# A change to a kernel

A Trainium2 kernel in raw Bass. Each change is traced through the code before it is run; then its result is given, and at the end why.

## The inputs

From the reference program:

~~~python
D_MODEL = 2048
BATCH = 1
SEQ = 512
DEPTH = 1
CONV_WIDTH = D_MODEL // 2
CONV_KERNEL = 31
N_HEADS = 8
HEAD_DIM = D_MODEL // (4 * N_HEADS)
V_DIM = 2 * HEAD_DIM
ATTN_WIDTH = N_HEADS * V_DIM
QK_WIDTH = 2 * N_HEADS * HEAD_DIM
Q_BLOCK = 128
NORM_EPS = 1e-6
SPLITS = (CONV_WIDTH, CONV_WIDTH, CONV_WIDTH, QK_WIDTH, QK_WIDTH, ATTN_WIDTH, ATTN_WIDTH, D_MODEL, D_MODEL)
IN_WIDTH = 3 * CONV_WIDTH + 2 * QK_WIDTH + 2 * ATTN_WIDTH + 2 * D_MODEL
_first_inputs = first_inputs
_narrow_inputs = first_inputs
CTX_LEN = 256
GRID_W = 64
D_MIX = D_MODEL
D_GDN = D_MIX // 2
D_RWKV = D_MIX - D_GDN
GDN_HEAD = 128
GDN_HEADS = D_GDN // GDN_HEAD
RWKV_HEAD = 64
RWKV_HEADS = D_RWKV // RWKV_HEAD
CONV_K = 5
CHUNK = 64
LORA_W = 96
LORA_A = 96
EPS = 1e-6
GN_EPS = 64e-5
GDN_COLS = 4 * D_GDN + 4 * GDN_HEADS
RWKV_SHIFT_COLS = 3 * D_RWKV + 2 * LORA_W + 2 * LORA_A
RWKV_COLS = RWKV_SHIFT_COLS + D_RWKV
IN_COLS = GDN_COLS + RWKV_COLS
_first_inputs_2 = second_inputs
def setup_inputs(seed=0):
    out = dict(first_inputs(seed))
    for name, value in second_inputs(seed + 1).items():
        if name != "x":
            out[name + "_2"] = value
    return out
def setup_inputs(seed=0):
    import zlib
    import numpy as np
    out = dict(_drawn_inputs(seed))
    spreads = {}
    factors = {'gdn_a_log_2': 2.824,
     'gdn_norm_g_2': 2.85,
     'rwkv_k_k_2': 2.701,
     'rwkv_gn_g_2': 2.968,
     'rwkv_gn_b_2': 3.024}
    for name, (base, spread) in spreads.items():
        noise = np.random.default_rng([zlib.crc32(name.encode()), seed]).standard_normal(out[name].shape)
        drawn = base * np.exp(spread * noise) if base else spread * noise
        out[name] = jnp.asarray(drawn.astype(out[name].dtype))
    for name, factor in factors.items():
        out[name] = (out[name] * factor).astype(out[name].dtype)
    return out
~~~

## The kernel

This version passes the check below. Parts that the changes do not touch are left out, as marked.

~~~python
import math
from contextlib import ExitStack
import numpy as np
import concourse.bass as bass
from concourse import mybir
F32 = mybir.dt.float32
F32R = mybir.dt.float32r
ALU = mybir.AluOpType
ACT = mybir.ActivationFunctionType
AX = mybir.AxisListType
P = 128
D = 2048
# ... lines 13 to 15 left out
TC = 256
# ... lines 17 to 21 left out
CK = 31
# ... lines 23 to 28 left out
NCH = TA // C
NCC = TC // C
GH, GD = 8, 128
GK = 5
RH, RD = 16, 64
RP = RH // 2
# ... lines 35 to 42 left out
class Link:
    def __init__(self, eng, sem):
        self.eng, self.sem, self.base, self.n, self.i, self.per = eng, sem, 0, 0, None, 0
    def __call__(self, ins):
        ins.then_inc(self.sem, 1)
        self.n += 1
        at = self.base + self.n
        self.eng.wait_ge(self.sem, at if self.i is None else self.i * self.per + at)
# ... lines 51 to 55 left out
class Stage:
# ... lines 57 to 72 left out
    def sems(self, name, n):
        return [self.sem(f"{name}{k}") for k in range(n)]
# ... lines 75 to 93 left out
class Projection:
    def __init__(self, nc, st, hT, w):
# ... lines 96 to 98 left out
        self.w_in = st.sems("w_in", 2)
# ... lines 100 to 114 left out
    def multiply(self, pe, n):
# ... lines 116 to 118 left out
        for kt in range(KT):
            for term, (x, y) in enumerate(TERMS):
# ... lines 121 to 142 left out
class Opening:
# ... lines 144 to 147 left out
    def __init__(self, nc, st, k, x, w, c, vectors, xs, hT):
# ... lines 149 to 164 left out
        self.w_in, self.x_in = st.sems("w_in", self.ROOM), st.sems("x_in", TT)
# ... lines 166 to 254 left out
    def turn(self, pe, b):
# ... lines 256 to 266 left out
def opening(nc, k, a, proj, xs, hT):
    with Stage(nc, "open") as st:
        k.ident_ok = st.sem("ident_ok")
        m = Opening(nc, st, k, a["x"][0], a["w_ada_groups"], a["c_columns"], a["opening_vectors"], xs, hT)
        with nc.Block() as block:
# ... lines 272 to 283 left out
            def _(pe):
                for i in range(2 * m.PAIRS):
                    for q in range(m.QUARTERS):
                        m.multiply(pe, m.QUARTERS * i + q)
                    if i % 2 == 0:
                        m.turn(pe, i // 2)
# ... lines 290 to 314 left out
class Conv:
# ... lines 316 to 327 left out
    def load(self, sp):
        for ct in range(CT):
            sp.dma_start(self.taps[:, ct, :], self.conv_w[ct * P:(ct + 1) * P, :]).then_inc(self.s["loaded"], 16)
        for j, v in enumerate(self.vecs):
# ... lines 332 to 347 left out
    def taps_of(self, dve, proj, i, part):
        link, nc = self.link, self.nc
        acc, u = self.convT[:, i, :], self.up[:, i % 2]
        first, end = (1 + 5 * part if part else 0), min(CK, 6 + 5 * part)
# ... lines 352 to 355 left out
        for j in range(first, end):
# ... lines 357 to 371 left out
    def centre(self, dve, half):
        dve.wait_ge(self.s["mean_ok"], 1)
        at = self.convT[:, 4 * half:4 * half + 4]
        self.link(self.nc.vector.tensor_tensor(at, at, self.mean.unsqueeze(1).to_broadcast([P, 4, T]), ALU.subtract))
# ... lines 376 to 392 left out
    def normalise(self, dve, half):
# ... lines 394 to 396 left out
        at = self.convT[:, 4 * half:4 * half + 4]
        self.link(self.nc.vector.tensor_tensor(at, at, self.rstd.unsqueeze(1).to_broadcast([P, 4, T]), ALU.mult))
# ... lines 399 to 413 left out
class Attention:
# ... lines 415 to 435 left out
    def load(self, sp):
        for j, v in enumerate(self.lams):
# ... lines 438 to 569 left out
    def output(self, dve, proj, h):
        nc, link = self.nc, self.link
        dve.wait_ge(self.s["root"], h + 1)
        at = self.attnT[:, h, :]
        link(nc.vector.reciprocal(self.rstd[:], self.rstd[:]))
        link(nc.vector.tensor_tensor(at, self.ps_o[:], self.rstd[:], ALU.mult))
        link(nc.vector.tensor_scalar(at, at, self.gcol[:], None, ALU.mult))
        dve.wait_ge(proj.ev, TILES_HEAD * h + 6)
        link(nc.vector.tensor_tensor(at, at, self.az[:, h % 2, :], ALU.mult))
        dve.sem_inc(self.s["o_out"], 1)
class Modulator:
# ... lines 581 to 583 left out
    def __init__(self, nc, st, k, parts):
        self.nc, self.k = nc, k
        self.vectors = parts[0][0]
# ... lines 587 to 594 left out
        self.w_in, self.stored = st.sems("mw_in", 2), st.sem("mstored")
        self.blocks = [(w.rearrange("(g j p) c -> g p j c", p=P, j=self.GROUP), c, mod, rows)
                       for _, w, mod, rows, first, end in parts for c in range(first, end, self.COLS)]
        self.groups = len(self.blocks) * (KT // self.GROUP)
    def load_vectors(self, sp):
        sp.wait_ge(self.s["v_ok"], 2)
        for j, v in enumerate(self.vectors):
# ... lines 602 to 647 left out
class Gates:
    def __init__(self, nc, st, p1):
        self.nc, self.p1 = nc, p1
        self.out = st.sb("gout", [P, 2, T])
        self.stored = st.sems("gstored", 2)
# ... lines 653 to 790 left out
class Merge:
    CT, UNITS, ROOM = CW // P, 2 * (D // P), 4
    SLICE = 2
    def __init__(self, nc, st, pair, p1, w, xs, dest):
# ... lines 795 to 802 left out
        self.w_in, self.g_in, self.stored = st.sems("w_in", self.ROOM), st.sems("g_in", self.ROOM), st.sems("stored", 2)
# ... lines 804 to 828 left out
    def multiply(self, pe, m):
# ... lines 830 to 833 left out
        for kt in range(self.CT):
            if m < 2 and kt % self.SLICE == 0:
                pe.wait_ge(self.x_split, (j * self.CT + kt) // self.SLICE + 1)
            for n, (x, y) in enumerate(TERMS):
# ... lines 838 to 891 left out
class RowProduct:
# ... lines 893 to 895 left out
    def __init__(self, nc, st, pair, w):
# ... lines 897 to 900 left out
        self.w_in = st.sems("w_in", 2)
# ... lines 902 to 930 left out
    def multiply(self, pe, n):
# ... lines 932 to 935 left out
        for t in range(TT):
# ... lines 937 to 939 left out
            for kt in range(self.KQ):
                for term, (x, y) in enumerate(TERMS):
# ... lines 942 to 948 left out
class Middle:
    CT2 = TC // P
    TURN = 16
    def __init__(self, nc, st, k, w, a, mod1, mod2, x1, hT, hc, merged):
# ... lines 953 to 974 left out
        self.part_in = st.sems("part_in", w.PARTS)
# ... lines 976 to 983 left out
    def load_gate(self, sp):
        first = 2 * D
        for to, row in ((self.gate[:], self.mod1[0, first:first + D]), (self.part[:, 0], self.a["b_ada"][0, first:first + D]),
                        (self.part[:, 1], self.a["g_post"][0])):
            sp.dma_start(to, row.partition_broadcast(P)).then_inc(self.s["gate_in"], 16)
# ... lines 989 to 1104 left out
    def variance2(self, dve, t):
        dve.wait_ge(self.s["sq2"], t + 1)
        at = slice(t, t + 1)
        self.nc.vector.tensor_scalar(self.stat[:, 2, at], self.stat[:, 1, at], 1.0 / D, EPS, ALU.mult, ALU.add).then_inc(self.s["var2"], 1)
    def root2(self, act_e, t):
        act_e.wait_ge(self.s["var2"], t + 1)
        at = slice(t, t + 1)
        self.nc.scalar.activation(self.stat[:, 2, at], self.stat[:, 2, at], ACT.Sqrt).then_inc(self.s["root2"], 1)
    def normalise(self, dve, t):
        dve.wait_ge(self.s["root2"], t + 1)
        at = slice(t, t + 1)
        self.link(self.nc.vector.reciprocal(self.stat[:, 2, at], self.stat[:, 2, at]))
        self.nc.vector.tensor_scalar(self.x[:, t, :], self.y[:, t, :], self.stat[:, 2, at], None, ALU.mult).then_inc(self.s["normed"], 1)
# ... lines 1118 to 1120 left out
    def turn(self, pe):
# ... lines 1122 to 1148 left out
def middle(nc, k, a, mod1, mod2, x1, hT, hc, merged):
    with Stage(nc, "mid") as st:
# ... lines 1151 to 1153 left out
        with nc.Block() as block:
# ... lines 1155 to 1169 left out
            def _(pe):
# ... lines 1171 to 1177 left out
                m.turn(pe)
# ... lines 1179 to 1233 left out
class Closing:
    def __init__(self, nc, st, w, a, mod2, x1, out):
# ... lines 1236 to 1246 left out
        self.done = st.sems("done", 2)
    def load(self, sp):
        first = 2 * D
        sp.dma_start(self.gate[:], self.mod2[0, first:first + D].partition_broadcast(P)).then_inc(self.s["gate_in"], 16)
        sp.dma_start(self.gain[:], self.a["b_ada_2"][0, first:first + D].partition_broadcast(P)).then_inc(self.s["gate_in"], 16)
# ... lines 1252 to 1362 left out
of_kinds = lambda *kinds: [n for n, tile in enumerate(TILES2) if tile[0] in kinds]
# ... lines 1364 to 1371 left out
class Projection2:
    def __init__(self, nc, st, hT, hc, w):
# ... lines 1374 to 1377 left out
        self.w_in = st.sems("w_in", 2)
# ... lines 1379 to 1398 left out
    def multiply(self, pe, n):
# ... lines 1400 to 1403 left out
        for h, first, end in ((self.h[0], 0, T), (self.h[1], T, TA)):
            if end > TILES2[n][3]:
                continue
            for kt in range(KT):
                for term, (x, y) in enumerate(TERMS):
                    last = self.nc.tensor.matmul(self.ps[0:width, n % 3, first:end], self.wb[:, n % 2, x, kt, 0:width],
# ... lines 1410 to 1412 left out
class DeltaGates:
# ... lines 1414 to 1421 left out
    def load(self, sp):
        sp.wait_ge(self.s["zeroed"], 1)
        for d in range(2):
            for j, src in enumerate(self.sources):
# ... lines 1426 to 1442 left out
    def spread(self, pe, proj):
        pe.wait_ge(proj.ev, 1)
        pe.wait_ge(self.s["placed"], 1)
        for first, end in ((0, T), (T, TA)):
            last = self.nc.tensor.matmul(proj.ps[:, 0, first:end], self.place[:], self.flat[:, first:end], start=True, stop=True)
# ... lines 1448 to 1480 left out
    def add_up(self, dve, d):
        nc, link = self.nc, self.link
        RUN, RUNS = 16, C // 16
        rows = slice(32 * d, 32 * d + 32)
        v = self.gT[rows, :].rearrange("p (m n) -> p m n", n=RUN)
        at = lambda n, size: size - 1 - n if d else n
        for n in range(1, RUN):
            to, fr = v[:, :, at(n, RUN)], v[:, :, at(n - 1, RUN)]
            link(nc.vector.tensor_tensor(to, to, fr, ALU.add))
        v = self.gT[rows, :].rearrange("p (c b n) -> p c b n", b=RUNS, n=RUN)
        before = self.gx[rows, 0, 0:NCH * RUNS].rearrange("p (c b) -> p c b", b=RUNS)
        for b in range(1, RUNS):
            to, fr, run = before[:, :, at(b, RUNS)], before[:, :, at(b - 1, RUNS)], v[:, :, at(b - 1, RUNS), at(RUN - 1, RUN)]
            if b == 1:
                link(nc.vector.tensor_copy(to, run))
            else:
                link(nc.vector.tensor_tensor(to, fr, run, ALU.add))
# ... lines 1498 to 1500 left out
class ShortConv:
    def __init__(self, nc, st, p2, conv_w, out):
# ... lines 1503 to 1507 left out
        self.stored = st.sems("cv_stored", 3)
# ... lines 1509 to 1555 left out
class Shift:
    def __init__(self, nc, st, p2, mu):
# ... lines 1558 to 1562 left out
        self.stored = st.sems("mx_st", 3)
# ... lines 1564 to 1573 left out
    def pieces(self, tile):
# ... lines 1575 to 1583 left out
    def mix(self, pool, proj, n):
# ... lines 1585 to 1587 left out
        for p, rows, q in self.pieces(tile):
            r = slice(p, p + rows)
            gx, gd = (y[r, 0:T].rearrange("p (a b) -> p a b", b=GRID) for y in (x, dx))
            sub = lambda to, a, b: link(nc.gpsimd.tensor_tensor(to, a, b, ALU.subtract))
            def neg(to, a):
                pool.sem_inc(self.s["tick"], 1)
                link(nc.gpsimd.tensor_scalar(to, a, -1.0, None, ALU.mult))
# ... lines 1595 to 1622 left out
class InverseNorms:
    ROWS = 2 * GH + RH
# ... lines 1625 to 1637 left out
    def start(self, dve):
        nc, at = self.nc, self.ROWS - 1
# ... lines 1640 to 1642 left out
        link(nc.vector.memset(self.one[:, at:at + 1], 1.0))
        link(nc.vector.memset(self.two[0:RD, at - 1:at], 1.0))
        link(nc.vector.memset(self.two[RD:P, at:at + 1], 1.0))
# ... lines 1646 to 1666 left out
    def add(self, pe, n):
# ... lines 1668 to 1673 left out
        parts = [(0, T, 0, len(SUM2))]
        if tokens == TA:
            parts.append((T, TA, T if kind == "rk" else CO, 2 * GH))
        for first, end, at, tiles in parts:
            for g in range(self.GROUP):
# ... lines 1679 to 1683 left out
                last = self.nc.tensor.matmul(self.ps[self.ROWS * g:self.ROWS * (g + 1), first:end], pick, self.sq[:, g, at:at + end - first],
# ... lines 1685 to 1689 left out
    def fold_groups(self, pe):
        pe.wait_ge(self.s["taken"], 1)
        for first, end in ((0, T), (T, TA)):
            last = self.nc.tensor.matmul(self.ps[0:self.ROWS, first:end], self.fold[:], self.sq[:, 0, first:end], start=True, stop=True)
# ... lines 1694 to 1710 left out
class OutputGates:
    def __init__(self, nc, st, p2):
        self.nc, self.p2 = nc, p2
        self.out = st.sb("zout", [P, 2, T])
        self.stored = st.sems("z_st", 2)
# ... lines 1716 to 1725 left out
def second(nc, k, a, hT, hc, gates_scr, p2, norms):
    with Stage(nc, "in2") as st:
# ... lines 1728 to 1738 left out
        with nc.Block() as block:
# ... lines 1740 to 1753 left out
            def _(pool):
# ... lines 1755 to 1757 left out
                for n in MIX2:
                    shift.mix(pool, proj, n)
# ... lines 1760 to 1825 left out
R_PARTS = (("home", C, R_AT + 2 * C, NCH), ("read", R_AT + 3 * C, C, T // C), ("turn", R_AT + 4 * C, 2 * C, NCH),
           ("mix", R_AT + 6 * C, 2 * C, T // C))
R_COLS = R_AT + 8 * C
class DeltaPrep:
    ROWS = InverseNorms.ROWS
    def __init__(self, nc, st, k, p2, norms, gates_scr, g_scr, systems):
# ... lines 1832 to 1850 left out
        self.x_in, self.stored = st.sems("x_in", 3), st.sems("stored", 2)
# ... lines 1852 to 1859 left out
    def load(self, sp, i):
# ... lines 1861 to 1867 left out
        for j, width in enumerate((T, TA, TA)):
# ... lines 1869 to 2068 left out
    def __init__(self, st, name, room=None):
# ... lines 2070 to 2080 left out
        a, after = (slice(j, HC), slice(0, j)) if d else (slice(0, j + 1), slice(j + 1, HC))
# ... lines 2082 to 2103 left out
STEPS = [(T // C + i, NCH - 1 - i, False) for i in range(NCC)] + [(i, T // C - 1 - i, True) for i in range(T // C)]
# ... lines 2105 to 2109 left out
class RwkvPrep:
# ... lines 2111 to 2114 left out
    def __init__(self, nc, st, k, p2, norms, w_up, a_up, vectors, r_scr, v_scr, bonus, systems):
        self.norms_in = norms
        self.nc, self.k, self.p2, self.r_scr, self.v_scr, self.bonus_out, self.systems = nc, k, p2, r_scr, v_scr, bonus, systems
# ... lines 2118 to 2143 left out
        self.x_in, self.stored, self.bonus_st = st.sems("x_in", 3), st.sems("stored", 3), st.sems("bonus_st", 2)
# ... lines 2145 to 2150 left out
    def load_all(self, sp):
        sp.dma_start(self.inv[:], self.norms_in).then_inc(self.s["loaded"], 16)
        for d in range(2):
            for j, row in enumerate((OFF_R + 3 * GW, OFF_R + 3 * GW + 2 * LW)):
                sp.dma_start(self.low[:, j, d, :], self.p2[row + d * LW:row + (d + 1) * LW, :]).then_inc(self.s["loaded"], 16)
        sp.dma_start(self.vec[:], self.vectors).then_inc(self.s["loaded"], 16)
    def load(self, sp, i):
# ... lines 2158 to 2160 left out
        rows = lambda at: slice(at + i * P, at + (i + 1) * P)
# ... lines 2162 to 2164 left out
        for d in range(2):
            for j, w in enumerate(self.ups):
# ... lines 2167 to 2252 left out
    def mask(self, dve, i, d, name):
# ... lines 2254 to 2256 left out
        first = self.ob(i, d)[:, :, col:col + C]
        both = bass.AP(first.tensor, first.offset, [first.ap[0], first.ap[1], [other - col, 2], first.ap[2]])
# ... lines 2259 to 2319 left out
    def values_out(self, act_e, i):
# ... lines 2321 to 2325 left out
        act_e.dma_start(self.v_scr[:, :, i:i + 1].rearrange("c p q v -> p (c q) v"), self.vt[:]).then_inc(self.s["v_st"], 16)
# ... lines 2327 to 2331 left out
    def store(self, sp, i, d):
# ... lines 2333 to 2339 left out
        for name, col, width, n in R_PARTS:
            to = self.r_scr[name][:, d, :, i:i + 1].rearrange("c p q x -> p (c q) x")
            x = ob[:, 0:n, col:col + width]
            if name in ("home", "read"):
                sp.dma_start(to, x).then_inc(done, 16)
            elif d == 0:
                for c in (slice(0, n // 2), slice(n // 2, n)):
                    sp.dma_start(to[:, c], x[:, c]).then_inc(done, 16)
            else:
                for h in range(2):
                    sp.dma_start(to[64 - 64 * h:P - 64 * h], x[64 * h:64 * h + 64]).then_inc(done, 16)
# ... lines 2351 to 2359 left out
def rwkv_prep(nc, k, p2, norms, w_up, a_up, vectors, r_scr, v_scr, bonus, systems):
    with Stage(nc, "rprep") as st:
        m = RwkvPrep(nc, st, k, p2, norms, w_up, a_up, vectors, r_scr, v_scr, bonus, systems)
        solver = Solver(st, "s")
        with nc.Block() as block:
            @block.gpsimd
            def _(pool):
                link = Link(pool, solver.chain)
                for n, (batch, d) in enumerate(((0, 0), (0, 1), (1, 0), (1, 1))):
# ... lines 2369 to 2457 left out
class DeltaScan:
    H = GH // 2
    def __init__(self, nc, st, g_scr, systems, slots):
# ... lines 2461 to 2474 left out
        self.loaded, self.inv_in = st.sems("gloaded", 2), st.sems("ginv_in", 3)
# ... lines 2476 to 2485 left out
    def load_inverse(self, sp, k):
        if k >= 3:
            sp.wait_ge(self.s["vn_ok"], 2 * (k - 2))
        for d in range(2):
            mats = self.systems[d, 0:NCH * GH, :].rearrange("(c h) (s t) -> c s h t", h=GH, t=C)
            sp.dma_start(self.inv[64 * d:64 * d + 64, k % 3], mats[STEPS[k][d]]).then_inc(self.inv_in[k % 3], 16)
    def middle(self, pe, k):
        pe.wait_ge(self.inv_in[k % 3], 32 * (k // 3) + 32)
# ... lines 2494 to 2533 left out
    def state_outputs(self, pe, k, g):
        u, H = k % 2, self.H
        n = 2 * (k - NCC) + g
# ... lines 2537 to 2550 left out
    def advance(self, pe, k, g):
# ... lines 2552 to 2558 left out
        for h in range(H):
            for d, bank in enumerate((self.work[g], self.far)):
                r = slice(64 * d, 64 * d + 64)
                last = self.nc.tensor.matmul(bank[:, h * GD:(h + 1) * GD], self.tok[r, u, H * g + h, C + GD:C + 2 * GD],
                                             self.y[r, g, h, :], start=True, stop=True)
        last.then_inc(self.s["st_ok"], 1)
    def store(self, act_e, k):
        H = self.H
        for g in range(2):
            act_e.wait_ge(self.s["o_ok"], 2 * (k - NCC) + g + 1)
            for d in range(2):
                r = slice(64 * d, 64 * d + 64)
                self.nc.scalar.activation(self.slots[STEPS[k][d]][r, H * g * GD:H * (g + 1) * GD], self.po[r, :],
                                          ACT.Copy).then_inc(self.s["o_out"], 1)
    def to_middle(self, act_e, k):
        act_e.wait_ge(self.s["mid_ps"], k + 1)
        for d in range(2):
            own = quarter(d, d)[0]
            self.nc.scalar.activation(self.mid[own], self.px[own], ACT.Copy).then_inc(self.s["mid_ok"], 1)
    def complete(self, act_e, k):
        act_e.wait_ge(self.s["off_ps"], k + 1)
        for d in range(2):
            own, other, off, diag = quarter(d, d)
            self.nc.scalar.activation(self.inv[own, k % 3, :, off], self.px[own], ACT.Copy, scale=-1.0).then_inc(self.s["inv_ok"], 1)
    def start(self, dve):
        self.link = Link(dve, self.vlink)
        self.link(self.nc.vector.memset(self.state[:], 0.0))
        dve.sem_inc(self.s["init"], 1)
        dve.sem_inc(self.s["s_out"], 2)
        self.clear(dve, 0)
    def clear(self, dve, k):
        dve.wait_ge(self.s["mid_ps"], k + 1)
        for d in range(2):
            own, other, off, diag = quarter(d, d)
            self.link(self.nc.vector.memset(self.inv[other, k % 3, :, diag], 0.0))
        dve.sem_inc(self.s["zeroed"], 1)
    def wide(self, x):
        return x[:].rearrange("p (h v) -> p h v", v=GD)
    def remainders(self, dve, k):
        u, H = k % 2, self.H
        dve.wait_ge(self.loaded[u], 64 * (k // 2) + 64)
        for g in range(2):
            dve.wait_ge(self.s["ks_ok"], 2 * k + g + 1)
            self.link(self.nc.vector.tensor_tensor(self.y[:, g], self.tok[:, u, H * g:H * g + H, C:C + GD], self.wide(self.work[g]), ALU.subtract))
            dve.sem_inc(self.s["y_ok"], 1)
    def weigh(self, dve, k):
        u, H = k % 2, self.H
        for g in range(2):
            dve.wait_ge(self.s["vn_ok"], 2 * k + g + 1)
            beta = self.tok[:, u, H * g:H * g + H, G_TOK - 1:G_TOK].to_broadcast([P, H, GD])
            self.link(self.nc.vector.tensor_tensor(self.y[:, g], self.wide(self.work[g]), beta, ALU.mult))
            dve.sem_inc(self.s["v_ok"], 1)
    def update(self, dve, k, g):
        nc, u, H, link, state = self.nc, k % 2, self.H, self.link, self.state
        if STEPS[k][2]:
            dve.wait_ge(self.s["o_ok"], 2 * (k - NCC) + g + 1)
        for d in range(2):
            decay = self.chan[:, u, d, H * g:H * g + H, 2 * C:G_CH].to_broadcast([P, H, GD])
            link(nc.vector.tensor_tensor(state[:, g, d], state[:, g, d], decay, ALU.mult))
        dve.wait_ge(self.s["st_ok"], 2 * k + g + 1)
        for d, bank in enumerate((self.work[g], self.far)):
            link(nc.vector.tensor_tensor(state[:, g, d], state[:, g, d], self.wide(bank), ALU.add))
        dve.sem_inc(self.s["s_out"], 1)
        if g == 1:
            dve.sem_inc(self.s["free"], 1)
class RwkvScan:
    A_, R_, M_AK, M_RB, M_RK, B_, K_ = (("home", R_AT + C), ("read", 0), ("home", R_AT), ("mix", 0), ("mix", C), ("turn", 0), ("turn", C))
    def __init__(self, nc, st, r_scr, v_scr, systems, oT, px, po):
        self.nc, self.r_scr, self.v_scr, self.systems, self.oT = nc, r_scr, v_scr, systems, oT
        self.ops = st.sb("rops", [P, 2, 2 * RP * (R_COLS - C)])
        self.parts = {name: self.ops[:, :, 2 * RP * (col - C):2 * RP * (col - C + width)].rearrange("p u (d q x) -> p u d q x", d=2, x=width)
                      for name, col, width, _ in R_PARTS}
        self.val = st.sb("rval", [P, 2, 3, RP, C])
        self.inv = st.sb("rinv", [P, 3, 2, RP, C])
        self.mid = st.sb("rmid", [P, RP, HC])
        self.state = st.sb("rstate", [P, 2, RP, RD])
        self.y = st.sb("ry", [P, 2, RP, RD])
        self.work = [st.ps(f"rwork{d}", [P, BANK]) for d in range(2)]
        self.po = [st.ps("ro", [P, BANK]), po]
        self.px = px
# ... lines 2639 to 2663 stand in the diff
        for d in range(2):
            mats = self.systems[d, NCH * GH:SYS, :].rearrange("(q h c) (s t) -> c h s q t", c=NCH, h=2, t=C)
            for h in range(2):
                at = 64 * (1 - h if d else h)
                sp.dma_start(self.inv[at:at + 64, k % 3, d], mats[STEPS[k][d], h]).then_inc(self.inv_in[k % 3], 16)
    def middle(self, pe, k):
        pe.wait_ge(self.inv_in[k % 3], 64 * (k // 3) + 64)
        if k > 0:
            pe.wait_ge(self.s["inv_ok"], 4 * k)
        for q in range(RP):
            for d in range(2):
                for h in range(2):
                    own, other, off, diag = quarter(h, d)
                    last = self.nc.tensor.matmul(self.px[own, q, :], self.inv[other, k % 3, d, q, diag], self.inv[other, k % 3, d, q, off],
                                                 start=True, stop=True)
        last.then_inc(self.s["mid_ps"], 1)
    def offdiagonal(self, pe, k):
        pe.wait_ge(self.s["mid_ok"], k + 1)
        for q in range(RP):
            for d in range(2):
                for h in range(2):
                    own, other, off, diag = quarter(h, d)
                    last = self.nc.tensor.matmul(self.px[own, q, :], self.inv[own, k % 3, d, q, off], self.mid[own, q, :],
                                                 start=True, stop=True)
        last.then_inc(self.s["off_ps"], 1)
    def term(self, bank, q, h, lhs, rhs, at, first, end):
        r, to = slice(64 * at, 64 * at + 64), slice(64 * h, 64 * h + 64)
        return self.nc.tensor.matmul(bank[to, q * C:(q + 1) * C], lhs[r, q], rhs[r, q], start=first and q == 0, stop=end and q == RP - 1)
    def part(self, k, d, at):
        name, col = at
# ... lines 2694 to 2700 stand in the diff
            for d in range(2):
                for h in range(2):
                    self.term(self.work[d], q, 1 - h if d else h, self.part(k, d, self.M_AK), self.val[:, u, d], h, True, False)
    def state_keys(self, pe, k):
        if k == 0:
            pe.wait_ge(self.s["init"], 1)
        else:
            pe.wait_ge(self.s["s_out"], k)
        for q in range(RP):
            for d in range(2):
                for h in range(2):
                    last = self.term(self.work[d], q, 1 - h if d else h, self.part(k, d, self.A_), self.state[:, d], h, False, True)
        last.then_inc(self.s["w_ok"], 1)
# ... lines 2714 to 2720 stand in the diff
                    last = self.term(self.po[d], q, h, self.state[:, d], self.part(k, d, self.R_), h, True, False)
        last.then_inc(self.s["ro_ok"], 1)
    def values(self, pe, k):
        pe.wait_ge(self.s["inv_ok"], 4 * k + 4)
        pe.wait_ge(self.s["zeroed"], 4 * k + 4)
        for d in range(2):
            pe.wait_ge(self.y_ok[d], k + 1)
            for q in range(RP):
                for h in range(2):
                    last = self.term(self.work[d], q, h, self.inv[:, k % 3, d], self.y[:, d], h, True, True)
            last.then_inc(self.s["u_ok"], 1)
    def value_outputs(self, pe, k):
        u = k % 2
        pe.wait_ge(self.s["ro_ok"], k - NCC + 1)
        for q in range(RP):
            for d in range(2):
                for h in range(2):
                    self.term(self.po[d], q, h, self.val[:, u, 2 * d], self.part(k, d, self.M_RK), 1 - h if d else h, False, False)
    def advance(self, pe, k):
        u = k % 2
        for d in range(2):
            pe.wait_ge(self.v_ok[d], k + 1)
        for n, col in enumerate((self.B_, self.K_)):
            for q in range(RP):
                for d in range(2):
                    for h in range(2):
                        rhs = self.val[:, u, 2 * d] if n else self.y[:, d]
                        last = self.term(self.work[d], q, h, self.part(k, d, col), rhs, 1 - h if d else h, n == 0, n == 1)
        last.then_inc(self.s["st_ok"], 1)
    def rest_outputs(self, pe, k):
        for q in range(RP):
            for d in range(2):
                for h in range(2):
                    last = self.term(self.po[d], q, h, self.y[:, d], self.part(k, d, self.M_RB), 1 - h if d else h, False, True)
        last.then_inc(self.s["o_ok"], 1)
    def wide(self, x):
        return x[:].rearrange("p (q v) -> p q v", v=RD)
    def negate(self, act_e, k):
        act_e.wait_ge(self.s["w_ok"], k + 1)
        self.nc.scalar.activation(self.y[:, 0], self.wide(self.work[0]), ACT.Copy, scale=-1.0).then_inc(self.y_ok[0], 1)
    def negate_other(self, dve, k):
        dve.wait_ge(self.s["w_ok"], k + 1)
        self.nc.vector.tensor_scalar(self.y[:, 1], self.wide(self.work[1]), -1.0, None, ALU.mult).then_inc(self.y_ok[1], 1)
    def take_values(self, act_e, k):
        act_e.wait_ge(self.s["u_ok"], 2 * k + 1)
        self.nc.scalar.activation(self.y[:, 0], self.wide(self.work[0]), ACT.Copy).then_inc(self.v_ok[0], 1)
    def take_other(self, dve, k):
        dve.wait_ge(self.s["u_ok"], 2 * k + 2)
        self.nc.vector.tensor_copy(self.y[:, 1], self.wide(self.work[1])).then_inc(self.v_ok[1], 1)
    def to_middle(self, act_e, k):
        act_e.wait_ge(self.s["mid_ps"], k + 1)
        self.nc.scalar.activation(self.mid[:], self.px[:], ACT.Copy).then_inc(self.s["mid_ok"], 1)
    def complete(self, act_e, k):
        act_e.wait_ge(self.s["off_ps"], k + 1)
        for d in range(2):
            for h in range(2):
                own, other, off, diag = quarter(h, d)
                self.nc.scalar.activation(self.inv[own, k % 3, d, :, off], self.px[own], ACT.Copy, scale=-1.0).then_inc(self.s["inv_ok"], 1)
    def clear(self, pool, k):
        pool.wait_ge(self.s["mid_ps"], k + 1)
        for d in range(2):
            for h in range(2):
                own, other, off, diag = quarter(h, d)
                self.nc.gpsimd.memset(self.inv[other, k % 3, d, :, diag], 0.0).then_inc(self.s["zeroed"], 1)
    def start(self, dve):
        self.link = Link(dve, self.vlink)
        self.link(self.nc.vector.memset(self.state[:], 0.0))
        dve.sem_inc(self.s["init"], 1)
        self.link(self.nc.vector.memset(self.oT[:], 0.0))
    def update(self, dve, k):
        nc, u, link, state = self.nc, k % 2, self.link, self.state
        dve.wait_ge(self.s["st_ok"], k + 1)
        for d in range(2):
            link(nc.vector.tensor_tensor(state[:, d], state[:, d], self.wide(self.work[d]), ALU.add))
        dve.sem_inc(self.s["added"], 1)
        decay = self.parts["home"][:, u, :, :, 0:1].to_broadcast([P, 2, RP, RD])
        link(nc.vector.tensor_tensor(state[:], state[:], decay, ALU.mult))
        dve.sem_inc(self.s["s_out"], 1)
    def collect(self, dve, k):
        if STEPS[k][2]:
            dve.wait_ge(self.s["o_ok"], k - NCC + 1)
# ... lines 2802 to 2807 left out
class HeadOutputs:
# ... lines 2809 to 2844 left out
    def start(self, dve):
        nc, link, at = self.nc, self.g.link, 2 * GH - 1
# ... lines 2847 to 2858 left out
    def fold(self, pe, t):
# ... lines 2860 to 2865 left out
        for c, slot in enumerate(self.slots):
# ... lines 2867 to 2926 left out
    def add_pair(self, pe, t):
        pe.wait_ge(self.s["r_squared"], t + 1)
        at = RH - 2 - 2 * t
        self.nc.tensor.matmul(self.r.po[0][0:RH, :], self.two[:, at:at + RH], self.sq[:, t % 2],
# ... lines 2931 to 2959 left out
def scans(nc, k, p2, gain, vectors, bonus, g_scr, r_scr, v_scr, systems, slots, late, yT):
    with Stage(nc, "scan") as st:
        g = DeltaScan(nc, st, g_scr, systems, slots)
        r_px = g.middle_bank[:, GH * HC:GH * HC + RP * HC].rearrange("p (q t) -> p q t", t=HC)
        r = RwkvScan(nc, st, r_scr, v_scr, systems, yT[:, GH:2 * GH], r_px, g.po)
# ... lines 2965 to 3128 left out
def program(nc, a, out):
    dram = lambda name, shape: nc.dram_tensor(name, shape, F32).ap()
# ... lines 3131 to 3136 left out
    r_scr = {name: dram(f"r_{name}", (n, 2, P, RP, width)) for name, _, width, n in R_PARTS}
    v_scr = dram("v_scr", (NCH, P, RP, C))
# ... lines 3139 to 3143 left out
    with Stage(nc, "all") as st:
# ... lines 3145 to 3148 left out
        with Stage(nc, "b") as s1:
# ... lines 3150 to 3160 left out
            second(nc, k, a, hT, hc, gates_scr, p2, norms)
        delta_prep(nc, k, p2, norms, gates_scr, g_scr, systems)
        rwkv_prep(nc, k, p2, norms, a["rwkv_w_up_2"][0], a["rwkv_a_up_2"][0], a["rwkv_vectors"], r_scr, v_scr, bonus, systems)
        with Stage(nc, "b2y") as s1:
            y2T = s1.sb("y2T", [P, KT, T])
            gT = y2T[:, 0:GH]
            with Stage(nc, "b2o") as s2:
                late = s2.sb("late", [P, T // C // 2, GW])
                slots = [gT[:, 2 * c:2 * c + 2, :].rearrange("p a n -> p (a n)") for c in range(T // C // 2)] + [late[:, c] for c in range(T // C // 2)]
                scans(nc, k, p2, a["gdn_norm_g_2"][0].unsqueeze(1), a["rwkv_out_vectors"], bonus, g_scr, r_scr, v_scr, systems, slots, late, y2T)
# ... lines 3171 to 3175 left out
def kernel(**inputs):
# ... lines 3177 to 3189 left out
    tile = lambda w, first, width, k0=0, k=KT: np.swapaxes(np.reshape(w[k0 * P:(k0 + k) * P, first:first + width], (k, P, width)), 0, 1)
# ... lines 3191 to 3197 left out
    for to, w in (("w_o_parts", "w_o"), ("w_out_parts", "w_out_2")):
        inputs[to] = np.stack([tile(inputs[w][0], b * BANK, BANK, q * RowProduct.KQ, RowProduct.KQ)
# ... lines 3200 to 3213 left out
~~~

## The check

Each version is built for the chip and then run in the instruction-level simulator with its race detector on. The run must end, and the outputs must be finite and agree with the reference within bounds. A version can fail by a data race, a semaphore race, a deadlock, NaN or inf, wrong values, a read of memory that it has not written, or a refusal by the build. The simulator fills memory that was never written with NaN and refuses most reads of bytes that still belong to an earlier tile. The race detector takes semaphore waits and drains, with what follows from them, as order. Queue order serves between TensorE's matmuls and transposes, except in the row-tile case below; on another engine it does not order a compute instruction's write after an earlier compute instruction's read, whatever the distance. It also counts as data races, when nothing orders them, two engines on one PSUM bank and 32-partition quadrant, reads included; two matmuls from different row tiles of one tiling mode into one bank and quadrant; and two Pool instructions in which different Q7 cores both read or both write the same 16 partitions, the cores being counted from each operand's start partition. A wait on an engine's compute instruction covers its earlier compute instructions. Most reads of SBUF or PSUM bytes last written under another tensor's name are refused, padding included.

## Change 1, to the kernel above

~~~diff
--- before.py
+++ after.py
@@ -2639,25 +2639,38 @@
         names = ("free", "w_ok", "u_ok", "ro_ok", "o_ok", "o_out", "st_ok", "added", "s_out", "init", "mid_ps", "mid_ok", "off_ps",
                  "inv_ok", "zeroed")
         self.s = {n: st.sem("r" + n) for n in names}
-        self.loaded, self.shown, self.inv_in = st.sems("rloaded", 2), st.sems("rshown", 2), st.sems("rinv_in", 3)
+        self.loaded, self.shown, self.inv_in = st.sems("rloaded", 4), st.sems("rshown", 4), st.sems("rinv_in", 3)
         self.y_ok, self.v_ok = st.sems("ry_ok", 2), st.sems("rv_ok", 2)
         self.vlink = st.sem("rvlink")
-    LOADS = 16 * 8
     def load(self, sp, k):
         u = k % 2
         if k >= 2:
             sp.wait_ge(self.s["free"], k - 1)
         c = [STEPS[k][d] for d in range(2)]
-        for d in range(2):
-            for name in ("home", "turn"):
-                sp.dma_start(self.parts[name][:, u, d], self.r_scr[name][c[d], d]).then_inc(self.loaded[u], 16)
-            sp.dma_start(self.val[:, u, d], self.v_scr[c[d]]).then_inc(self.loaded[u], 16)
-        sp.dma_start(self.val[64:P, u, 2], self.v_scr[c[1], 0:64]).then_inc(self.loaded[u], 16)
-        sp.dma_start(self.val[0:64, u, 2], self.v_scr[c[1], 64:P]).then_inc(self.loaded[u], 16)
+        even, odd = self.loaded[2 * u], self.loaded[2 * u + 1]
+        home, turn = self.parts["home"], self.parts["turn"]
+        at = 64 * (k // 2)
+        sp.dma_start(home[:, u, 0], self.r_scr["home"][c[0], 0]).then_inc(even, 16)
+        sp.dma_start(home[:, u, 1], self.r_scr["home"][c[1], 1]).then_inc(odd, 16)
+        sp.wait_ge(even, at + 16)
+        sp.dma_start(turn[:, u, 0], self.r_scr["turn"][c[0], 0]).then_inc(even, 16)
+        sp.wait_ge(odd, at + 16)
+        sp.dma_start(turn[:, u, 1], self.r_scr["turn"][c[1], 1]).then_inc(odd, 16)
+        sp.wait_ge(even, at + 32)
+        sp.dma_start(self.val[:, u, 0], self.v_scr[c[0]]).then_inc(even, 16)
+        sp.dma_start(self.val[:, u, 1], self.v_scr[c[1]]).then_inc(even, 16)
+        sp.wait_ge(odd, at + 32)
+        sp.dma_start(self.val[64:P, u, 2], self.v_scr[c[1], 0:64]).then_inc(odd, 16)
+        sp.dma_start(self.val[0:64, u, 2], self.v_scr[c[1], 64:P]).then_inc(odd, 16)
         if STEPS[k][2]:
-            for d in range(2):
-                for name in ("read", "mix"):
-                    sp.dma_start(self.parts[name][:, u, d], self.r_scr[name][c[d], d]).then_inc(self.shown[u], 16)
+            read, mix = self.parts["read"], self.parts["mix"]
+            first, second, shown = self.shown[2 * u], self.shown[2 * u + 1], 32 * ((k - NCC) // 2)
+            sp.dma_start(read[:, u, 0], self.r_scr["read"][c[0], 0]).then_inc(first, 16)
+            sp.wait_ge(even, at + 64)
+            sp.dma_start(read[:, u, 1], self.r_scr["read"][c[1], 1]).then_inc(first, 16)
+            sp.dma_start(mix[:, u, 0], self.r_scr["mix"][c[0], 0]).then_inc(second, 16)
+            sp.wait_ge(first, shown + 32)
+            sp.dma_start(mix[:, u, 1], self.r_scr["mix"][c[1], 1]).then_inc(second, 16)
     def load_inverse(self, sp, k):
         if k >= 3:
             sp.wait_ge(self.s["u_ok"], 2 * (k - 2))
@@ -2694,7 +2707,8 @@
         return self.parts[name][:, k % 2, d, :, col:col + C]
     def value_keys(self, pe, k):
         u = k % 2
-        pe.wait_ge(self.loaded[u], self.LOADS * (k // 2 + 1))
+        pe.wait_ge(self.loaded[2 * u], 64 * (k // 2 + 1))
+        pe.wait_ge(self.loaded[2 * u + 1], 64 * (k // 2 + 1))
         if k > 0:
             pe.wait_ge(self.s["added"], k)
         for q in range(RP):
@@ -2714,7 +2728,8 @@
     def state_outputs(self, pe, k):
         if k > NCC:
             pe.wait_ge(self.s["o_out"], k - NCC)
-        pe.wait_ge(self.shown[k % 2], 64 * ((k - NCC) // 2 + 1))
+        pe.wait_ge(self.shown[2 * (k % 2)], 32 * ((k - NCC) // 2 + 1))
+        pe.wait_ge(self.shown[2 * (k % 2) + 1], 32 * ((k - NCC) // 2 + 1))
         for q in range(RP):
             for d in range(2):
                 for h in range(2):
~~~

### Trace

1. The diff, in order.
 - `loaded` and `shown` grow from 2 to 4 semaphores each, and `LOADS` goes.
 - `load`: the eight loads of `home`, `turn` and `val` are split over `even` = `loaded[2u]` and `odd` = `loaded[2u+1]`, with SP waits between them.
 - `load`, shown steps: the four loads of `read` and `mix` are split over `first` and `second`, with two more SP waits.
 - `value_keys`: one PE wait becomes two.
 - `state_outputs`: one PE wait becomes two.
 No buffer, bank or shape changes.

2. Are all bytes still loaded?
 - The old loop wrote `home` and `turn` for d = 0, 1, `val[:, u, 0]` and `val[:, u, 1]` from `v_scr[c[d]]`, and the two halves of `val[:, u, 2]` from the swapped halves of `v_scr[c[1]]`.
 - The new code has `home` 0 from `c[0]`, `home` 1 from `c[1]`, the same for `turn`, `val` 0 from `c[0]`, `val` 1 from `c[1]`, then `val[64:P, u, 2]` from `v_scr[c[1], 0:64]` and `val[0:64, u, 2]` from `v_scr[c[1], 64:P]`.
 - `read` and `mix` each have d = 0 with `c[0]` and d = 1 with `c[1]`.
 - Sources, destinations and names agree one for one: eight and four loads.

3. Totals on `even` and `odd`.
 - `even`: `home` 0, `turn` 0, `val` 0, `val` 1, so 4 × 16 = 64 per step.
 - `odd`: `home` 1, `turn` 1 and two halves, also 64.
 - The pair u is used every second step, so before step k each stands at 64 * (k // 2): k = 0 and 1 give 0, k = 2 and 3 give 64, k = 11 gives 320.
 - PE waits for 64 * (k // 2 + 1): 64 at k = 0, 128 at k = 2, 384 at k = 11, on both. The old total 128 is split evenly, so PE sees all eight loads complete.

4. Can an SP wait be met by the wrong increments? The Trainium skill's DMA page warns that two DMAs in flight on one semaphore can fill a partial count between them, and that only the full count tells that data landed.
 - Step k = 0, `even`: `home` 0 is alone in flight, and `wait_ge(even, 16)` needs all 16 of it. `turn` 0 is issued after that wait, and `wait_ge(even, 32)` needs all of both. Only then do `val` 0 and `val` 1 go out together. The next wait on `even` is 64, the full sum, on SP or PE. No one waits for 48.
 - `odd`: `home` 1 alone, wait 16; `turn` 1 alone, wait 32; then two halves together, waited for at 64 by PE only.
 - At a middle step, k = 6: `at` = 192, and the waits are 208, 224 and 256 on `even`, 208 and 224 on `odd`. The pattern repeats, provided both stand at 192 on entry.

5. Do they stand at `at` on entry? On steps without shown loads, SP does not itself wait for the final 64. At k = 2, could step 0's `val` loads still be in flight, so that 64 + 16 is met by a mixture?
 - `sp.wait_ge(self.s["free"], k - 1)` needs `free` >= 1 first.
 - The increment of `free` for this class lies in left-out lines, and those lines are not altered. The printed chain before the end of a step is `value_keys` on PE with both full waits, then `w_ok`, `y_ok`, `u_ok`, `v_ok`, `st_ok` and `update`.
 - `free` must follow a step's last readers of slot u for the reload of that slot to be ordered at all, and every reader in PE follows both waits. A step-k increment therefore comes after step k-2's waits have passed, and both counters are exact on entry.

6. Counts on `first` and `second`. `first` takes `read` 0 and `read` 1; `second` takes `mix` 0 and `mix` 1; 32 each per shown step.
 - With C = `CHUNK` = 64 and TC = 256, NCC is 4 and T // C is 8, so shown steps are k = 4 to 11.
 - k = 4 (u = 0): base 0, PE waits 32. k = 5 (u = 1): base 0, waits 32 on the other pair. k = 6: `shown` = 32, and SP waits for 64 on `first`; PE waits 32 * 2 = 64. k = 11: base 96, PE waits 128.
 - NCC is even, so parity and (k - NCC) // 2 go together.
 - `read` 0 and `read` 1 may both be in flight, but the wait is `shown + 32`, the full sum. `mix` 0 and `mix` 1 may overlap, and only PE waits on `second`, for the full sum.
 - Step k-2's PE waits on these precede its `ro_ok` and `o_ok`, and `collect` waits for `o_ok`; the slot's reuse stays gated by `free`.

7. Who else reads the moved loads? `value_outputs` reads `val` and the `mix` part M_RK behind `state_outputs`' `ro_ok`; `rest_outputs` reads M_RB from `mix` later in PE; `advance` reads `turn` and `val`. All are matmuls on PE after both pairs of waits. DVE `update` reads the decay column of `home` after `st_ok`, which follows those PE waits. Lines 2802 to 2807 and 2965 to 3128 are left out; a use of `r.loaded` or `r.LOADS` there cannot be seen. No printed line uses either beyond those altered.

8. Can the added SP waits deadlock? Each wait names a semaphore raised only by DMAs that the same SP queue issued earlier.
 - `even` at 16: `home` 0 precedes it. `odd` at 16: `home` 1 precedes. `even` at 32: `turn` 0 precedes. `odd` at 32: `turn` 1 precedes. `even` at 64: `val` 0 and `val` 1 precede. `first` at `shown + 32`: `read` 1 precedes.
 - Those DMAs wait on no engine once issued; the skill's DMA page says DMA engines do not wait on semaphores. Other SP loads behind them are only delayed. No cycle forms.

9. Is a load ordered wrongly against old readers? All writes still come after the single `free` wait at the head of `load`, in the same SP stream. `val[64:P, u, 2]` and `val[0:64, u, 2]` are disjoint, as are the `home`, `turn`, `read` and `mix` ranges, by `R_PARTS` column ranges and by d.

10. Semaphore room: this class goes from 27 to 31 semaphores, against the 256 on the core, of which some are reserved. The whole total cannot be formed, but the growth is four. Names "rloaded0" to "rloaded3" and "rshown0" to "rshown3" do not clash with printed ones.

11. Weighing. No fault is found. The riskiest new place is the intermediate waits on shared semaphores; it closes because each is reached with only DMAs counted in full on that semaphore, `sp.wait_ge(even, at + 32)` standing before the `val` loads being the key line. The forecast is a pass, with the remaining doubt in the left-out lines.

Verdict before the run: it passes the check (chance of passing: 90 in 100).

### Result

The version passed the check. It also gave the right result on a Trainium2 chip.

## Why change 1 passed

A near version failed with a semaphore race:

~~~text
SemaphoreRace: SP (I-25236) waits for semaphore $136 scan_rloaded0 >= 16, which can be met by SP (I-25233) (incremented it to 16) and also by SP (I-25234) (incremented it to 32): on hardware the wait may pass after either.
~~~

From that version to this one:

~~~diff
--- before.py
+++ after.py
@@ -2640,8 +2640,7 @@
                  "inv_ok", "zeroed")
         self.s = {n: st.sem("r" + n) for n in names}
-        self.loaded, self.shown, self.inv_in = st.sems("rloaded", 2), st.sems("rshown", 2), st.sems("rinv_in", 3)
+        self.loaded, self.shown, self.inv_in = st.sems("rloaded", 4), st.sems("rshown", 4), st.sems("rinv_in", 3)
         self.y_ok, self.v_ok = st.sems("ry_ok", 2), st.sems("rv_ok", 2)
         self.vlink = st.sem("rvlink")
-    LOADS = 16 * 8
     def load(self, sp, k):
         u = k % 2
@@ -2649,20 +2648,28 @@
             sp.wait_ge(self.s["free"], k - 1)
         c = [STEPS[k][d] for d in range(2)]
-        here, shown = 128 * (k // 2), 64 * ((k - NCC) // 2)
-        pieces = [(self.parts[name][:, u, d], self.r_scr[name][c[d], d]) for d in range(2) for name in ("home", "turn")]
-        pieces += [(self.val[:, u, d], self.v_scr[c[d]]) for d in range(2)]
-        pieces += [(self.val[64:P, u, 2], self.v_scr[c[1], 0:64]), (self.val[0:64, u, 2], self.v_scr[c[1], 64:P])]
-        for n, (to, x) in enumerate(pieces):
-            if n >= 2:
-                sp.wait_ge(self.loaded[u], here + 16 * (n - 1))
-            sp.dma_start(to, x).then_inc(self.loaded[u], 16)
+        even, odd = self.loaded[2 * u], self.loaded[2 * u + 1]
+        home, turn = self.parts["home"], self.parts["turn"]
+        at = 64 * (k // 2)
+        sp.dma_start(home[:, u, 0], self.r_scr["home"][c[0], 0]).then_inc(even, 16)
+        sp.dma_start(home[:, u, 1], self.r_scr["home"][c[1], 1]).then_inc(odd, 16)
+        sp.wait_ge(even, at + 16)
+        sp.dma_start(turn[:, u, 0], self.r_scr["turn"][c[0], 0]).then_inc(even, 16)
+        sp.wait_ge(odd, at + 16)
+        sp.dma_start(turn[:, u, 1], self.r_scr["turn"][c[1], 1]).then_inc(odd, 16)
+        sp.wait_ge(even, at + 32)
+        sp.dma_start(self.val[:, u, 0], self.v_scr[c[0]]).then_inc(even, 16)
+        sp.dma_start(self.val[:, u, 1], self.v_scr[c[1]]).then_inc(even, 16)
+        sp.wait_ge(odd, at + 32)
+        sp.dma_start(self.val[64:P, u, 2], self.v_scr[c[1], 0:64]).then_inc(odd, 16)
+        sp.dma_start(self.val[0:64, u, 2], self.v_scr[c[1], 64:P]).then_inc(odd, 16)
         if STEPS[k][2]:
-            for d in range(2):
-                for n, name in enumerate(("read", "mix")):
-                    if 2 * d + n < 2:
-                        sp.wait_ge(self.loaded[u], here + 16 * (7 + n))
-                    else:
-                        sp.wait_ge(self.shown[u], shown + 16 * (n + 1))
-                    sp.dma_start(self.parts[name][:, u, d], self.r_scr[name][c[d], d]).then_inc(self.shown[u], 16)
+            read, mix = self.parts["read"], self.parts["mix"]
+            first, second, shown = self.shown[2 * u], self.shown[2 * u + 1], 32 * ((k - NCC) // 2)
+            sp.dma_start(read[:, u, 0], self.r_scr["read"][c[0], 0]).then_inc(first, 16)
+            sp.wait_ge(even, at + 64)
+            sp.dma_start(read[:, u, 1], self.r_scr["read"][c[1], 1]).then_inc(first, 16)
+            sp.dma_start(mix[:, u, 0], self.r_scr["mix"][c[0], 0]).then_inc(second, 16)
+            sp.wait_ge(first, shown + 32)
+            sp.dma_start(mix[:, u, 1], self.r_scr["mix"][c[1], 1]).then_inc(second, 16)
     def load_inverse(self, sp, k):
         if k >= 3:
@@ -2701,5 +2708,6 @@
     def value_keys(self, pe, k):
         u = k % 2
-        pe.wait_ge(self.loaded[u], self.LOADS * (k // 2 + 1))
+        pe.wait_ge(self.loaded[2 * u], 64 * (k // 2 + 1))
+        pe.wait_ge(self.loaded[2 * u + 1], 64 * (k // 2 + 1))
         if k > 0:
             pe.wait_ge(self.s["added"], k)
@@ -2721,5 +2729,6 @@
         if k > NCC:
             pe.wait_ge(self.s["o_out"], k - NCC)
-        pe.wait_ge(self.shown[k % 2], 64 * ((k - NCC) // 2 + 1))
+        pe.wait_ge(self.shown[2 * (k % 2)], 32 * ((k - NCC) // 2 + 1))
+        pe.wait_ge(self.shown[2 * (k % 2) + 1], 32 * ((k - NCC) // 2 + 1))
         for q in range(RP):
             for d in range(2):
~~~

The added SP waits sit in the middle of a stream of loads, so each could be met by a mixture of DMAs in flight. It holds because every SP wait asks for the sum of everything issued so far on its semaphore. At k = 0, `home` 0 is alone on `even` at `sp.wait_ge(even, at + 16)`, since `home` 1 counts on `odd`. `turn` 0 follows, and `sp.wait_ge(even, at + 32)` needs both. The two `val` loads then overlap, but the next wait is for 64. On `first`, `shown + 32` is likewise the full sum.

The near version counted all eight pieces on `self.loaded[u]` and let two go before `sp.wait_ge(self.loaded[u], here + 16 * (n - 1))`. At n = 2 the target was 16 with 32 issued. The message says that wait can be met by I-25233 or I-25234, likely `home` 0 and `turn` 0. The checker's rule lies behind the message: among DMA increments like these, an increment that the wait did not count must be ordered after the wait or after the increments that it counted. The Trainium skill's DMA page agrees that DMAs in flight on one semaphore fill a partial count together.

Those near waits only paced issue; PE still waited for full totals. An early pass would likely not have harmed data on a chip (not run).

The trace in hindsight. The forecast was right. Step 4 decided it, with steps 5 and 6: each SP target equals the total issued on its semaphore. Recounts agree: 208, 224 and 256 on `even` at k = 6, 384 at k = 11, `first` at 64 for k = 6, and 27 semaphores growing to 31.

One phrase in step 7 goes beyond the print: "All are matmuls on PE after both pairs of waits". `advance` also serves k = 0 to 3, where `load` issues no shown loads; its operands need only the `loaded` pair. The order of the calls is left out.

Step 5 rested on the unseen increment of `free`, and step 7 on unseen uses of `r.loaded` or `r.LOADS`. The pass settles both doubts for the simulator, and the separate chip run gave the right result.

To carry over. When waits are put between DMAs that share a semaphore, check at each wait that its target equals the full sum of all increments issued on that semaphore so far, or that each increment beyond the target is ordered after the wait or after the increments that it counts; otherwise a smaller target can be met by either DMA in flight, even if the wait only paces issue.
